# A change to a kernel

A Trainium2 kernel in raw Bass. Each change is traced through the code before it is run; then its result is given, and at the end why.

## The inputs

From the reference program:

~~~python
D_MODEL = 1024
BATCH = 1
SEQ = 256
DEPTH = 1
SSM_EXPAND = 2
D_INNER = SSM_EXPAND * D_MODEL
SSM_HEAD_DIM = 64
SSM_HEADS = D_INNER // SSM_HEAD_DIM
SSM_GROUPS = 4
SSM_STATE = 128
SSM_CONV = 4
SSM_CHUNK = 128
D_CONV = D_INNER + 2 * SSM_GROUPS * SSM_STATE
ATT_HEADS = 16
ATT_HEAD_DIM = 64
ATT_KV_GROUPS = 4
ATT_HPG = ATT_HEADS // ATT_KV_GROUPS
ATT_WIDTH = ATT_HEADS * ATT_HEAD_DIM
KV_WIDTH = ATT_KV_GROUPS * ATT_HEAD_DIM
CMP_BLOCK = 32
CMP_STRIDE = 16
CMP_HIDDEN = 256
SLC_BLOCK = 64
SLC_TOPK = 16
WINDOW = 512
ATT_Q_BLOCK = 64
FORCE_BONUS = 1000.0
N_BRANCH = 2
EPS = 1e-6
NEG_INF = -1e30
IN_SIZES = (D_INNER, D_CONV, SSM_HEADS, ATT_WIDTH, 6 * KV_WIDTH, 3 * ATT_HEADS, ATT_WIDTH, N_BRANCH * D_MODEL)
IN_SPLITS = tuple(int(v) for v in np.cumsum(IN_SIZES)[:-1])
IN_TOTAL = int(sum(IN_SIZES))
kernel_name = 'hybrid_ssd_nsa_griffin_block'
_drawn_inputs = setup_inputs
def setup_inputs(seed: int = 0) -> dict:
    key = jax.random.key(seed)
    ks = jax.random.split(key, 24)
    nl = DEPTH
    def nrm(k, shape, sd):
        return jax.random.normal(k, shape, jnp.float32) * sd
    dt0 = jnp.exp(jax.random.uniform(ks[9], (nl, SSM_HEADS), jnp.float32, math.log(1e-3), math.log(1e-1)))
    fan_cmp = CMP_BLOCK * ATT_HEAD_DIM
    return {
        'x': nrm(ks[0], (BATCH, SEQ, D_MODEL), 1.0),
        'c': nrm(ks[1], (BATCH, D_MODEL), 1.0),
        'w_ada': nrm(ks[2], (nl, D_MODEL, 3 * D_MODEL), 0.5 * D_MODEL ** -0.5),
        'b_ada': nrm(ks[3], (nl, 3 * D_MODEL), 0.01),
        'g_pre': 1.0 + nrm(ks[4], (nl, D_MODEL), 0.05),
        'g_post': 1.0 + nrm(ks[5], (nl, D_MODEL), 0.05),
        'w_in': nrm(ks[6], (nl, D_MODEL, IN_TOTAL), D_MODEL ** -0.5),
        'conv_w': nrm(ks[7], (nl, SSM_CONV, D_CONV), SSM_CONV ** -0.5),
        'conv_b': nrm(ks[8], (nl, D_CONV), 0.01),
        'dt_bias': dt0 + jnp.log(-jnp.expm1(-dt0)),
        'a_log': jnp.log(jax.random.uniform(ks[10], (nl, SSM_HEADS), jnp.float32, 1.0, 16.0)),
        'd_skip': 1.0 + nrm(ks[11], (nl, SSM_HEADS), 0.1),
        'g_ssm_norm': 1.0 + nrm(ks[12], (nl, D_INNER), 0.05),
        'w_ssm_out': nrm(ks[13], (nl, D_INNER, D_MODEL), D_INNER ** -0.5),
        'cmp_pos_k': nrm(ks[14], (nl, CMP_BLOCK, ATT_HEAD_DIM), 0.1),
        'cmp_w1_k': nrm(ks[15], (nl, fan_cmp, CMP_HIDDEN), fan_cmp ** -0.5),
        'cmp_w2_k': nrm(ks[16], (nl, CMP_HIDDEN, ATT_HEAD_DIM), CMP_HIDDEN ** -0.5),
        'cmp_pos_v': nrm(ks[17], (nl, CMP_BLOCK, ATT_HEAD_DIM), 0.1),
        'cmp_w1_v': nrm(ks[18], (nl, fan_cmp, CMP_HIDDEN), fan_cmp ** -0.5),
        'cmp_w2_v': nrm(ks[19], (nl, CMP_HIDDEN, ATT_HEAD_DIM), CMP_HIDDEN ** -0.5),
        'w_nsa_out': nrm(ks[20], (nl, ATT_WIDTH, D_MODEL), ATT_WIDTH ** -0.5),
        'w_out': nrm(ks[21], (nl, D_MODEL, D_MODEL), D_MODEL ** -0.5),
    }
def setup_inputs(seed=0):
    import zlib
    import numpy as np
    out = dict(_drawn_inputs(seed))
    spreads = {}
    factors = {'b_ada': 4.38,
     'conv_b': 8.0,
     'd_skip': 2.923,
     'g_ssm_norm': 2.891,
     'cmp_pos_k': 64.0,
     'cmp_pos_v': 6.157,
     'cmp_w1_k': 5.192,
     'cmp_w2_k': 5.071}
    for name, (base, spread) in spreads.items():
        noise = np.random.default_rng([zlib.crc32(name.encode()), seed]).standard_normal(out[name].shape)
        drawn = base * np.exp(spread * noise) if base else spread * noise
        out[name] = jnp.asarray(drawn.astype(out[name].dtype))
    for name, factor in factors.items():
        out[name] = (out[name] * factor).astype(out[name].dtype)
    return out
~~~

## The kernel

This version passes the check below. Parts that the changes do not touch are left out, as marked.

~~~python
import math
import numpy as np
import concourse.bass as bass
from concourse import mybir
P = 128
SEQ, D_MODEL = 256, 1024
D_INNER, SSM_HEADS, HEAD_DIM, SSM_GROUPS, STATE, CHUNK = 2048, 32, 64, 4, 128, 128
ATT_HEADS, KV_GROUPS, HPG = 16, 4, 4
CMP_BLOCK, CMP_STRIDE, CMP_HIDDEN = 32, 16, 256
N_CMP = (SEQ - CMP_BLOCK) // CMP_STRIDE + 1
EPS = 1e-6
NEG = -1e30
KT = D_MODEL // P
# ... lines 14 to 29 left out
def weight_units():
    units = [("dtg", 0, 0)]
    units += [("b", j, 0) for j in range(4)] + [("c", j, 0) for j in range(4)]
# ... lines 33 to 44 stand in the diff
    return units
UNITS = weight_units()
# ... lines 47 to 49 left out
def schedule():
    after = {}
# ... lines 52 to 59 stand in the diff
        b = 17 + 8 * g
        put(b, ("xt", (g, 0)))
# ... lines 62 to 68 left out
        put(b + 9, ("ssq", g))
        for j in range(TPG + 2):
# ... lines 71 to 99 stand in the diff
    steps = []
    for u in range(len(UNITS)):
# ... lines 102 to 110 left out
SPLIT_IDX, NATIVE_IDX, TILE_IDX = {}, {}, {}
for _u, (_kind, _j, _part) in enumerate(UNITS):
    if _kind in NATIVE:
        NATIVE_IDX[_u] = len(NATIVE_IDX)
    else:
        SPLIT_IDX[_u] = len(SPLIT_IDX)
# ... lines 117 to 123 stand in the diff
    HAPPENS[_s] = _seen.get(_s[0], 0)
# ... lines 125 to 142 left out
    elif _kind in ("z", "za", "w1k", "w1v"):
# ... lines 144 to 156 left out
for _name, _n in (("ident", P), ("ones", P), ("tri", P), ("tri_strict", P), ("mask_sl", P), ("mask_qk", P),
# ... lines 158 to 163 stand in the diff
    ALU, ACT, AX = mybir.AluOpType, mybir.ActivationFunctionType, mybir.AxisListType
    cursor = [(nc.sbuf_base + 63) // 64 * 64]
    def place(name, shape, dt, at=None):
        size = (int(np.prod(shape[1:])) * (2 if dt == bf16 else 4) + 63) // 64 * 64
        off = cursor[0] if at is None else at
        if at is None:
            cursor[0] += size
        return nc.alloc_sbuf_tensor_at(name, shape, dt, offset=off)
# ... lines 172 to 174 left out
    RAW = place("w_raw", [P, RAW_SLOTS, 1024], f32)
# ... lines 176 to 182 left out
    CW = place("conv_half", [P, 120], f32)
    MOD = place("mod", [P, 16], f32)
    AB = place("ada_scale", [P, 16], f32)
    GG = place("gate_times_g", [P, 2, 8], f32)
    GATE = place("att_gate", [P, 2, ATT_HEADS, 3], f32)
    SM = place("softmax_small", [P, 2, 4, 4], f32)
    ys_at = cursor[0]
    F0 = place("dt_gate_T", [P, SEQ], f32)
    DTT = place("dt_gate_tok", [P, 2, P], f32)
    DT = place("dt", [P, 2, SSM_HEADS], f32)
    DTW = place("dt_work", [P, 6, 2, SSM_HEADS], f32)
    ADT4 = place("adt4", [P, 2, 4, SSM_HEADS], f32)
# ... lines 195 to 199 left out
    AEX = place("exp_a_log", [P, SSM_HEADS], f32)
# ... lines 201 to 213 left out
    over_at = cursor[0]
    kb = 1024
    assert over_at + 48 * kb <= 229344, over_at
    ADA = place("w_ada_shift_scale", [P, KT, 2048], f32, at=z_at)
# ... lines 218 to 224 stand in the diff
    BTOK = place("b_tok", [P, 4, STATE], f32, at=q_at + 16 * kb)
# ... lines 226 to 242 left out
    TH = place("tanh_tmp", [P, 2, SEQ], f32, at=over_at + 44 * kb)
    HIDK = place("hid_k_T", [P, 2, 60], f32, at=over_at + 46 * kb)
# ... lines 245 to 255 stand in the diff
    ALK = place("alibi_k", [P, 2, SEQ], bf16, at=over_at + 47 * kb)
    VT = place("v_T", [P, 2, SEQ], f32, at=over_at + 26 * kb)
    OH = place("o_hi", [P, 8, SEQ], f32r, at=h_at)
    OL = place("o_lo", [P, 8, SEQ], f32r, at=h_at + 8 * kb)
    MH = place("merged_hi", [P, 8, SEQ], f32r, at=z_at)
# ... lines 261 to 267 stand in the diff
    def par(name, lo=0, hi=None):
        a, b = PAR[name]
        return PR[:, a + lo:(b if hi is None else a + hi)]
# ... lines 271 to 274 left out
    SB = [nc.alloc_psum_tensor(f"score{i}", [P, 512], f32) for i in range(2)]
    TB = [nc.alloc_psum_tensor(f"small{i}", [P, 512], f32) for i in range(2)]
    YB = [nc.alloc_psum_tensor(f"y{i}", [P, 512], f32) for i in range(2)]
    sems = {}
    def sem(name):
        if name not in sems:
            sems[name] = nc.alloc_semaphore(name)
        return sems[name]
    ada_in = [sem(f"ada_in{k}") for k in range(KT)]
    w_in = [sem(f"w_in{r}") for r in range(RAW_SLOTS)]
    par_in_s, cst_in_s, cst2_in_s, x_in, al_in, al2_in, xr_in, out_done = map(
        sem, ("params_in", "consts_in", "consts2_in", "x_in", "alibi_in", "alibi2_in", "xr_in", "out_done"))
    hi_ready, lo_ready, unit_mm, native_mm = map(sem, ("hi_ready", "lo_ready", "unit_mm", "native_mm"))
    g_free, t_full, t_free, s_full, s_free, y_full, y_free = (
# ... lines 289 to 298 stand in the diff
    mm_done = [sem("mm0"), sem("mm1")]
# ... lines 300 to 307 stand in the diff
    def conv_src(kind, j):
# ... lines 309 to 311 left out
    def wait_small_full(eng, key):
        eng.wait_ge(t_full[T_IDX[key] % 2], T_IDX[key] // 2 + 1)
    def wait_small_out(eng, key):
        eng.wait_ge(t_free[T_IDX[key] % 2], T_IDX[key] // 2 + 1)
    def wait_tile_full(eng, tile):
        u = UNITS.index(tile + (LAST_PART.get(tile[0], 0),))
        if u in SPLIT_IDX:
            eng.wait_ge(unit_mm, SPLIT_IDX[u] + 1)
        else:
            eng.wait_ge(native_mm, NATIVE_IDX[u] + 1)
# ... lines 322 to 326 left out
    def wait_tile_out(eng, tile):
        if tile in out_count:
            eng.wait_ge(g_free[TILE_IDX[tile] % 2], out_count[tile])
        else:
            eng.wait_ge(gated, TH_IDX[tile] + 1)
# ... lines 332 to 336 left out
        kind, j, part = UNITS[u]
# ... lines 338 to 352 left out
    with nc.Block() as block:
        @block.sync
        def _(sp):
# ... lines 356 to 366 left out
            for u in range(2, len(UNITS)):
                if u >= RAW_SLOTS:
                    v = u - RAW_SLOTS
                    if v in SPLIT_IDX:
                        sp.wait_ge(lo_ready, SPLIT_IDX[v] + 1)
# ... lines 372 to 389 stand in the diff
            pe.wait_ge(cst_in_s, 16)
            pe.wait_ge(sqx_done, 1)
            for k in range(KT):
                last = nc.tensor.matmul(YB[0][:, 0:SEQ], cst("ones"), SQX[:, k, :], start=(k == 0), stop=(k == KT - 1))
            last.then_inc(ssx_full, 1)
# ... lines 395 to 409 stand in the diff
                    pe.wait_ge(t_free[n % 2], n // 2)
                return TB[n % 2]
            def end_small(ins, key):
                ins.then_inc(t_full[T_IDX[key] % 2], 1)
            tiles = list(TILE_IDX)
            def weight_unit(u):
                kind, j, part = UNITS[u]
                if kind == "ag":
# ... lines 418 to 426 stand in the diff
                bank = GB[tile % 2]
                if part == 0 and tile >= 2:
# ... lines 429 to 468 left out
            for step in STEPS:
# ... lines 470 to 472 left out
                elif what == "dtT":
# ... lines 474 to 476 left out
                    for c in range(2):
                        last = nc.tensor.transpose(bank[:, P * c:P * c + P], F0[:, P * c:P * c + P], ident)
                    end_small(last, key)
# ... lines 480 to 486 stand in the diff
                                         cst("tri"), start=True, stop=True)
                    last = nc.tensor.matmul(bank[:, 256:256 + SSM_HEADS], cst("tri_strict"), ADT4[:, 0, 0, :],
# ... lines 489 to 600 left out
                    wait_tile_out(pe, ("vw" if i else "vs", 0))
                    wait_tile_out(pe, ("vw" if i else "vs", 1))
# ... lines 603 to 607 left out
                elif what == "cs":
                    key = step + (0,)
                    bank = begin_small(key)
                    for j in (6, 7):
                        wait_tile_out(pe, ("q", j))
                    wait_small_out(pe, ("kcp", 0, 0))
                    for qt in range(2):
                        for h in range(ATT_HEADS):
                            o = 256 * qt + 16 * h
# ... lines 617 to 660 left out
                elif what == "pv":
                    n = Y_IDX[step]
                    bank = YB[n % 2]
                    if n >= 2:
# ... lines 665 to 671 stand in the diff
                        wait_small_out(pe, ("pt", h, 0))
                        wait_small_out(pe, ("pt", h, 1))
                    nc.tensor.matmul(bank[:, 0:SEQ], VC[:, g, i % 2, :], PCT[:, g, :], start=True, stop=False,
                                     skip_group_check=True)
                    for b in range(2):
                        for kt in range(2):
                            for k in range(2):
                                src = PT[:, k, b, 0:SEQ] if kt == 0 else PT[:, k, b, SEQ:SEQ + P]
# ... lines 680 to 692 stand in the diff
                        wait_y_out(pe, ("pv", 7))
# ... lines 694 to 697 left out
        def _(act):
# ... lines 699 to 710 left out
            def read_out(tile):
                if tile is None:
                    return
# ... lines 714 to 721 stand in the diff
                        act.wait_ge(gated, max(v for k, v in TH_IDX.items() if k[0] in CONV and conv_index(*k) == ci - 2) + 1)
                    nc.scalar.activation(ACC[:, ci % 2, :], bank, ACT.Identity, bias=CW[:, 96 + col:97 + col],
                                         scale=CW[:, 4 * col + 3:4 * col + 4]).then_inc(conv_acc, 1)
# ... lines 725 to 740 left out
                elif kind in ("kc", "vc"):
                    nc.scalar.copy(KVC[:, j + 2 * (kind == "vc"), :], bank).then_inc(g_free[t % 2], 1)
                elif kind in ("vs", "vw"):
                    if kind == "vw":
                        wait_small_full(act, ("vt", 0, 0))
                    nc.scalar.copy(VT[:, j, :], bank).then_inc(g_free[t % 2], 1)
                elif kind in ("ks", "kw"):
                    for half in range(2):
                        for dup in range(2):
                            nc.scalar.copy(KH[64 * dup:64 * dup + 64, 2 * j + half, int(kind == "kw"), :],
# ... lines 751 to 755 left out
                elif kind == "mg":
                    nc.scalar.activation(MT[:, j, :], bank, ACT.Tanh, scale=0.5).then_inc(g_free[t % 2], 1)
                elif kind == "nsa":
# ... lines 759 to 765 stand in the diff
            act.wait_ge(x_in, 16)
            nc.scalar.activation(SQX[:], XT[:], ACT.Square).then_inc(sqx_done, 1)
            act.wait_ge(par_in_s, 16)
            nc.scalar.activation(AEX[:], par("a_log"), ACT.Exp).then_inc(a_exp, 1)
# ... lines 770 to 779 stand in the diff
            for n in range(1, AHEAD):
                split_hi(n)
            act.wait_ge(cw_ready, 1)
            done = None
            for step in LATE_STEPS:
# ... lines 785 to 787 left out
                release = t_free[T_IDX[key] % 2] if key in T_IDX else None
# ... lines 789 to 795 left out
                elif what == "dtT":
                    wait_small_full(act, key)
                    nc.scalar.copy(DTT[:], bank[:, 0:2 * P].rearrange("p (c f) -> p c f", c=2)).then_inc(release, 1)
# ... lines 799 to 808 stand in the diff
                    nc.scalar.copy(HI4[:], bank[:, 0:2 * P].rearrange("p (c l) -> p c l", c=2)).then_inc(hi4_done, 1)
# ... lines 810 to 841 left out
                elif what == "ynhi":
                    act.wait_ge(ynf_done, i + 1)
                    nc.scalar.copy(YNH[:, i, :], YT[:, i % 2, :]).then_inc(ynh_done, 1)
                elif what == "hidT":
                    wait_small_full(act, key)
# ... lines 847 to 864 stand in the diff
                                              bank[rows, 0:256].rearrange("p (g d) -> p g d", g=KV_GROUPS))
                    last.then_inc(release, 1)
# ... lines 867 to 887 left out
                elif what == "pt":
                    wait_small_full(act, key)
                    if i >= 2:
                        wait_y_full(act, ("pv", i // 2 - 1))
                    nc.scalar.copy(PT[:, i % 2, :, 0:SEQ], bank[:, :].rearrange("p (b q) -> p b q", b=2)).then_inc(release, 1)
# ... lines 893 to 903 stand in the diff
        def _(dve):
            count = [0]
            def link(ins):
                count[0] += 1
                ins.then_inc(dve_seq, 1)
                dve.wait_ge(dve_seq, count[0])
# ... lines 910 to 923 left out
            def read_out(tile):
# ... lines 925 to 929 left out
                if kind in CONV:
                    ci, col = conv_index(kind, j), conv_src(kind, j)
                    dve.wait_ge(conv_acc, ci + 1)
                    for tap in (2, 1, 0):
                        s = 3 - tap
                        ins = nc.vector.scalar_tensor_tensor(ACC[:, ci % 2, s:SEQ], GB[t % 2][:, 0:SEQ - s],
# ... lines 936 to 953 left out
                    gate(tile, HID[0:60, int(kind == "w1v"), :], GB[t % 2][0:60, 0:CMP_HIDDEN], 60)
                elif kind in ("ks", "kw"):
                    br = int(kind == "kw")
                    for half in range(2):
                        for dup in range(2):
                            dve.wait_ge(kh_done, 8 * br + 4 * j + 4)
                            rows = slice(64 * dup, 64 * dup + 64)
# ... lines 961 to 963 left out
                elif kind == "q":
                    for half in range(2):
                        dve.wait_ge(qh_done, 2 * j + 2)
                        last = nc.vector.scalar_tensor_tensor(QS[64:128, 2 * j + half, :], GB[t % 2][64 * half:64 * half + 64, 0:SEQ],
                                                              HEAD_DIM ** -0.5, QS[0:64, 2 * j + half, :], ALU.mult, ALU.subtract)
# ... lines 969 to 974 stand in the diff
                    if j >= 2:
                        dve.wait_ge(ml_done, j - 1)
# ... lines 977 to 985 left out
            dve.wait_ge(ssx_full, 1)
            nc.vector.tensor_scalar(RX[:, 0, :], YB[0][:, 0:SEQ], 1.0 / D_MODEL, EPS, ALU.mult, ALU.add).then_inc(varx_done, 1)
            dve.wait_ge(rx_done, 1)
# ... lines 989 to 998 stand in the diff
                                        ALU.add).then_inc(h_f32, 1)
                if k >= 1:
                    dve.wait_ge(h_hi, k)
# ... lines 1002 to 1007 left out
            for step in LATE_STEPS:
# ... lines 1009 to 1011 left out
                release = t_free[T_IDX[key] % 2] if key in T_IDX else None
                if what == "gemm":
# ... lines 1014 to 1016 left out
# ... lines 1017 to 1045 stand in the diff
                    nc.vector.tensor_tensor(TP[32:64], acs[32:64], HI4[32:64], ALU.subtract).then_inc(cols_ready, 1)
                    nc.vector.tensor_copy(ST[64:96], HI4[64:96]).then_inc(cols_ready, 1)
                    nc.vector.tensor_tensor(ST[96:128], acs[96:128], HI4[96:128], ALU.subtract).then_inc(cols_ready, 1)
# ... lines 1049 to 1097 left out
                elif what == "cs":
                    wait_small_full(dve, key)
                    dve.wait_ge(cst2_in_s, 16)
                    sc = bank[:, :].rearrange("p (t h j) -> p t h j", t=2, h=ATT_HEADS)
# ... lines 1102 to 1105 left out
                    nc.vector.tensor_tensor(CSW[:], CSW[:], CSM[:, 0].unsqueeze(3).to_broadcast([P, 2, ATT_HEADS, 16]),
# ... lines 1107 to 1113 stand in the diff
                    valid = cst("valid_c").rearrange("p (t j) -> p t j", t=2).unsqueeze(2).to_broadcast([P, 2, ATT_HEADS, 16])
# ... lines 1115 to 1135 left out
                elif what == "pt":
                    key1 = step + (1,)
# ... lines 1138 to 1145 stand in the diff
                elif what == "pv":
                    n = Y_IDX[step]
                    wait_y_full(dve, step)
                    dve.wait_ge(gated, TH_IDX[("za", i)] + 1)
                    nc.vector.tensor_tensor(ZA[:, i, :], ZA[:, i, :], YB[n % 2][:, 0:SEQ], ALU.mult).then_inc(y_free[n % 2], 1)
# ... lines 1151 to 1178 stand in the diff
            def link(ins):
# ... lines 1180 to 1187 stand in the diff
                pool.wait_ge(consts_made, n + 1)
            pool.wait_ge(cst_in_s, 16)
            pool.wait_ge(cst2_in_s, 16)
            nc.gpsimd.tensor_copy(IDB[:], cst("ident")).then_inc(consts_made, 1)
            nc.gpsimd.tensor_copy(MSL[:], cst("mask_sl")).then_inc(consts_made, 1)
            nc.gpsimd.tensor_copy(MQK[:], cst("mask_qk")).then_inc(consts_made, 1)
            def moving_rows(quad):
                for c in range(2):
                    oh = cst("onehot", 4 * quad, 4 * quad + 4).unsqueeze(2).to_broadcast([P, 4, P])
                    nc.gpsimd.tensor_tensor(MV[:, c, :, :], TP[:, c, :].unsqueeze(1).to_broadcast([P, 4, P]), oh,
                                            ALU.mult).then_inc(mv_done, 1)
# ... lines 1199 to 1205 stand in the diff
                    g = i[0]
# ... lines 1207 to 1221 left out
                elif what == "ea":
                    wait_small_out(pool, key)
                    g = i // 2
                    nc.gpsimd.tensor_tensor(CE[:], EA[:], CTT[:, g, CHUNK:SEQ].unsqueeze(1).to_broadcast([P, 4, P]),
# ... lines 1226 to 1248 stand in the diff
    onehot = (i[:, None] % SSM_HEADS == np.arange(SSM_HEADS)[None, :]).astype(f)
# ... lines 1250 to 1300 left out
    for u, (kind, j, part) in enumerate(UNITS):
        if kind in w1:
# ... lines 1303 to 1338 left out
~~~

## The check

Each version is built for the chip and then run in the instruction-level simulator with its race detector on. The run must end, and the outputs must be finite and agree with the reference within bounds. A version can fail by a data race, a semaphore race, a deadlock, NaN or inf, wrong values, a read of memory that it has not written, or a refusal by the build. The simulator fills memory that was never written with NaN and refuses most reads of bytes that still belong to an earlier tile.

## Change 1, to the kernel above

~~~diff
--- before.py
+++ after.py
@@ -33,12 +33,13 @@
     for g in range(SSM_GROUPS):
         units += [("x", TPG * g + j, 0) for j in range(TPG)] + [("z", TPG * g + j, 0) for j in range(TPG)]
     units += [("kc", j, 0) for j in range(2)] + [("vc", j, 0) for j in range(2)]
+    units += [("za", j, 0) for j in range(6)]
+    units += [("za", 6, 0), ("ag", 0, 0), ("za", 7, 0), ("ag", 0, 1)]
     units += [("w1k", 0, part) for part in range(4)] + [("w1v", 0, part) for part in range(4)]
-    for kind in ("ks", "vs", "kw", "vw"):
-        units += [(kind, j, 0) for j in range(2)]
-    for j in range(8):
-        units += [("q", j, 0), ("ag", 0, j)]
-    units += [("za", j, 0) for j in range(8)]
+    for n, kind in enumerate(("ks", "vs", "kw", "vw")):
+        for j in range(2):
+            units += [(kind, j, 0)] + ([("ag", 0, 2 + 2 * n + j)] if n < 3 else [])
+    units += [("q", j, 0) for j in range(8)]
     units += [("mg", j, 0) for j in range(16)]
     units += [("ssm", j, part) for j in range(8) for part in range(2)]
     units += [("nsa", j, 0) for j in range(8)] + [("out", j, 0) for j in range(8)]
@@ -52,8 +53,9 @@
     def put(u, *steps):
         after.setdefault(u, []).extend(steps)
     put(2, ("dtT", 0))
-    put(6, ("acs", 0))
-    put(8, ("bt", 0))
+    put(3, ("dtE", 0))
+    put(4, ("dtL", 0))
+    put(8, ("bt", 0), ("acs", 0))
     put(11, ("cb", 0))
     put(12, ("cb", 1))
     for g in range(SSM_GROUPS):
@@ -71,29 +73,31 @@
             for ahead, name in ((2, "ynlo"), (1, "ynhi"), (0, "yn")):
                 if 0 <= j - ahead < TPG:
                     put(b + 11 + j, (name, TPG * g + j - ahead))
-    put(43, ("blk", 0))
-    put(45, ("blk", 1))
-    put(51, ("hidT", 0))
-    put(54, ("hidT", 1))
-    put(55, ("kcp", 0))
-    put(56, ("vcp", 0))
-    put(58, ("vt", 0))
-    put(62, ("vt", 1))
-    za = UNITS.index(("za", 0, 0))
-    put(za, ("agR", 0))
-    put(za + 1, ("agT", 0))
-    put(za + 1, ("cs", 0))
-    put(za + 3, ("cs2", 0))
-    put(za + 5, ("ct", 0))
-    put(za + 6, ("ct", 1))
+    put(47, ("blk", 1))
+    put(48, ("blk", 0))
+    at = UNITS.index
+    put(at(("w1k", 0, 3)) + 2, ("hidT", 0))
+    put(at(("w1v", 0, 3)) + 2, ("hidT", 1))
+    put(at(("w1v", 0, 3)) + 1, ("kcp", 0))
+    put(at(("w1v", 0, 3)) + 4, ("vcp", 0))
+    put(at(("vs", 1, 0)) + 2, ("vt", 0))
+    put(at(("vw", 1, 0)) + 2, ("vt", 1))
+    put(at(("vs", 0, 0)), ("zero", 0))
+    put(at(("ag", 0, 7)), ("agG", 0))
+    t0 = at(("q", 0, 0)) + 2
+    put(t0 + 7, ("cs", 0))
+    put(t0 + 9, ("cs2", 0))
+    put(t0 + 11, ("ct", 0))
+    put(t0 + 12, ("ct", 1))
     for h in range(ATT_HEADS):
-        put(za + 2 + 2 * h, ("sc", h))
-        put(za + 3 + 2 * h, ("ex", h))
-        put(za + 4 + 2 * h, ("ps", h))
-        put(za + 6 + 2 * h, ("pt", h))
+        put(t0 + 2 * h, ("sc", h))
+        put(t0 + 1 + 2 * h, ("ex", h))
+        put(t0 + 2 + 2 * h, ("ps", h))
+        put(t0 + 4 + 2 * h, ("pt", h))
+    last_h = at(("mg", 15, 0))
     for p in range(ATT_HEADS // 2):
-        put(za + 10 + 4 * p, ("pv", p))
-        put(max(za + 26, za + 11 + 4 * p), ("osp", p))
+        put(max(t0 + 8 + 4 * p, t0 + 13) if p < 2 else t0 + 8 + 4 * p, ("pv", p))
+        put(max(last_h + 3, t0 + 9 + 4 * p), ("osp", p))
     out0 = UNITS.index(("out", 0, 0))
     for m in range(7):
         put(out0 + 1 + m, ("osq", m))
@@ -117,7 +121,7 @@
     if _part == 0 and _kind != "ag":
         TILE_IDX[(_kind, _j)] = len(TILE_IDX)
 SPLIT_UNITS = sorted(SPLIT_IDX)
-T_STEPS = ("dtT", "acs", "bt", "cb", "xt", "ea", "st", "ssq", "hidT", "kcp", "vcp", "vt", "cs", "ct", "pt", "agT")
+T_STEPS = ("dtT", "acs", "bt", "cb", "xt", "ea", "st", "ssq", "hidT", "kcp", "vcp", "vt", "cs", "ct", "pt")
 T_IDX, S_IDX, Y_IDX, HAPPENS = {}, {}, {}, {}
 _seen = {}
 for _s in STEPS:
@@ -158,6 +162,7 @@
                   ("onehot", SSM_HEADS), ("bias_c", 2 * 16 * 16), ("valid_c", 2 * 16)):
     _cst(_name, _n)
 RAW_SLOTS, HI_SLOTS, LO_SLOTS = 4, 4, 4
+FINAL_DVE = 6
 AHEAD = LO_SLOTS - 1
 def build(nc, xT, par_in, cst_in, alibi_q, alibi_k, w_ada1, wpack, out):
     f32, f32r, bf16 = mybir.dt.float32, mybir.dt.float32r, mybir.dt.bfloat16
@@ -218,7 +223,6 @@
     XT = place("x_T", [P, KT, SEQ], f32, at=over_at)
     SQX = place("x_sq", [P, KT, SEQ], f32, at=over_at + 8 * kb)
     RX = place("rstd_x", [P, 2, SEQ], f32, at=over_at + 16 * kb)
-    ROWS = place("ada_rows", [P, 512], f32, at=over_at + 18 * kb)
     XG = place("x_conv_T", [P, 2, TPG, SEQ], f32, at=q_at)
     BTT = place("b_T", [P, 4, SEQ], f32, at=q_at + 8 * kb)
     CTT = place("c_T", [P, 4, SEQ], f32, at=q_at + 12 * kb)
@@ -245,11 +249,11 @@
     KCH = place("k_cmp_hi", [P, KV_GROUPS, 16], f32r, at=over_at + 46 * kb + 512)
     KCL = place("k_cmp_lo", [P, KV_GROUPS, 16], f32r, at=over_at + 46 * kb + 768)
     MT = place("merge_tanh", [P, 16, SEQ], f32, at=over_at)
-    CSW = place("cmp_scores", [P, 2, ATT_HEADS, 16], f32, at=over_at)
-    CSM = place("cmp_small", [P, 3, 2, ATT_HEADS], f32, at=over_at + 2 * kb)
+    CSW = place("cmp_scores", [P, 2, ATT_HEADS, 16], f32, at=ys_at + 4 * kb)
+    CSM = place("cmp_small", [P, 3, 2, ATT_HEADS], f32, at=ys_at + 6 * kb)
     E = place("probs", [P, 2, 2, 384], f32, at=over_at + 16 * kb)
     PT = place("probs_T", [P, 2, 2, 384], f32, at=over_at + 22 * kb)
-    PC = place("cmp_probs", [P, 2, ATT_HEADS, 32], f32, at=over_at + 22 * kb)
+    PC = place("cmp_probs", [P, 2, ATT_HEADS, 32], f32, at=ys_at)
     PCT = place("cmp_probs_T", [P, KV_GROUPS, SEQ], f32, at=over_at + 28 * kb)
     VC = place("v_cmp", [P, KV_GROUPS, 2, P], f32, at=over_at + 32 * kb)
     ALQ = place("alibi_q", [P, ATT_HEADS * SEQ], bf16, at=over_at + 36 * kb)
@@ -261,7 +265,6 @@
     ML = place("merged_lo", [P, 8, SEQ], f32r, at=z_at + 8 * kb)
     MTMP = place("merge_tmp", [P, 2, 2, SEQ], f32, at=over_at + 16 * kb)
     SQO = place("out_sq", [P, 2, SEQ], f32, at=over_at + 20 * kb)
-    ROWS2 = place("ada_gate_rows", [P, 256], f32, at=over_at + 4 * kb)
     RF = place("rstd_out", [P, 2, SEQ], f32, at=over_at + 24 * kb)
     XR = place("x_residual", [P, 8, SEQ], f32, at=over_at + 28 * kb)
     OUT = place("out_T", [P, 8, SEQ], f32, at=q_at - 8 * kb)
@@ -289,10 +292,10 @@
         [sem(f"{n}{b}") for b in range(2)]
         for n in ("g_free", "t_full", "t_free", "s_full", "s_free", "y_full", "y_free"))
     consts_made, zeros = sem("consts_made"), sem("zeros")
-    cw_ready, sqx_done, ssx_full, varx_done, rx_done, ada_full, rows_done, modT_full, h_f32, h_hi, h_ready = map(
-        sem, ("cw_ready", "sqx", "ssx_full", "varx", "rx", "ada_full", "rows", "modT_full", "h_f32", "h_hi_done", "h_ready"))
-    abs_done, dt_exp, dt_u, dt_ln, a_exp, gate_tanh, adt_done, hi4_done, cols_ready = map(
-        sem, ("abs", "dt_exp", "dt_u", "dt_ln", "a_exp", "gate_tanh", "adt", "hi4", "cols_ready"))
+    cw_ready, sqx_done, ssx_full, varx_done, rx_done, ada_full, h_f32, h_hi, h_ready = map(
+        sem, ("cw_ready", "sqx", "ssx_full", "varx", "rx", "ada_full", "h_f32", "h_hi_done", "h_ready"))
+    abs_done, dt_exp, dt_u, dt_ln, dt_inv, a_exp, gate_tanh, adt_done, hi4_done, cols_ready = map(
+        sem, ("abs", "dt_exp", "dt_u", "dt_ln", "dt_inv", "a_exp", "gate_tanh", "adt", "hi4", "cols_ready"))
     conv_acc, th_full, gated = map(sem, ("conv_acc_s", "th_full", "gated"))
     xds_done, mv_done, ce_done, ypre_done, ysq_done, rn_done, ynf_done, ynh_done, yn_done = map(
         sem, ("xds", "mv", "ce", "ypre", "ysq", "rn", "ynf", "ynh", "yn"))
@@ -300,8 +303,9 @@
     blk_done = [sem("blk0"), sem("blk1")]
     kch_done, kh_done, qh_done, cs_sub, cs_exp, pc_done, max_done, p_done, oh_done, o_split = map(
         sem, ("kch", "kh", "qh", "cs_sub", "cs_exp", "pc", "max", "p", "oh", "o_split"))
-    rows2_done, mf_done, mh_done, ml_done, osq_full, varf_done, rf_done, fin_done = map(
-        sem, ("rows2", "mf", "mh", "ml", "osq_full", "varf", "rf", "fin"))
+    gg_done, mf_done, mh_done, ml_done, osq_full, varf_done, rf_done = map(
+        sem, ("gg", "mf", "mh", "ml", "osq_full", "varf", "rf"))
+    fin_done = [sem("fin_vector"), sem("fin_gpsimd")]
     dve_seq, act_seq, pool_seq = sem("dve_seq"), sem("act_seq"), sem("pool_seq")
     def conv_index(kind, j):
         return {"b": j, "c": 4 + j, "x": 8 + j}[kind]
@@ -372,18 +376,18 @@
                     else:
                         sp.wait_ge(native_mm, NATIVE_IDX[v] + 1)
                 sp.dma_start(RAW[:, u % RAW_SLOTS, :], wpack[u]).then_inc(w_in[u % RAW_SLOTS], 16)
-                if u == UNITS.index(("q", 0, 0)):
+                if u == UNITS.index(("vw", 0, 0)):
                     wait_small_full(sp, ("vcp", 0, 0))
-                    sp.wait_ge(zeros, 8)
+                    sp.wait_ge(zeros, 6)
                     sp.dma_start(ALQ[0:6].bitcast(mybir.dt.uint16), alibi_q).then_inc(al_in, 16)
                     sp.dma_start(ALK[0:6].bitcast(mybir.dt.uint16), alibi_k).then_inc(al2_in, 16)
                 if u == UNITS.index(("out", 0, 0)):
                     wait_y_out(sp, ("pv", 7))
                     sp.dma_start(XR[:], xT).then_inc(xr_in, 16)
-            for m in range(8):
-                sp.wait_ge(fin_done, m + 1)
-                sp.dma_start(out[:, m, :], OUT[:, m, :]).then_inc(out_done, 16)
-            sp.wait_ge(out_done, 8 * 16)
+            for m, (who, value) in ((6, (1, 1)), (0, (0, 1)), (2, (0, 2)), (4, (0, 3))):
+                sp.wait_ge(fin_done[who], value)
+                sp.dma_start(out[:, m:m + 2, :], OUT[:, m:m + 2, :]).then_inc(out_done, 16)
+            sp.wait_ge(out_done, 4 * 16)
         @block.tensor
         def _(pe):
             ident = cst("ident")
@@ -395,15 +399,10 @@
             pe.wait_ge(par_in_s, 16)
             for k in range(KT):
                 pe.wait_ge(ada_in[k], 16)
-                for j in range(4):
-                    last = nc.tensor.matmul(SB[0][32 * j:32 * j + 1, :], par("c", k, k + 1), ADA[:, k, 512 * j:512 * j + 512],
-                                            start=(k == 0), stop=(k == KT - 1))
+                for t in range(16):
+                    last = nc.tensor.matmul(SB[0][:, t:t + 1], ADA[:, k, P * t:P * t + P], par("c", k, k + 1),
+                                            start=(k == 0 and t == 0), stop=(k == KT - 1), skip_group_check=True)
             last.then_inc(ada_full, 1)
-            pe.wait_ge(rows_done, 4)
-            pe.wait_ge(zeros, 1)
-            for m in range(4):
-                last = nc.tensor.transpose(SB[1][:, P * m:P * m + P], ROWS[:, P * m:P * m + P], ident)
-            last.then_inc(modT_full, 1)
             def begin_small(key):
                 n = T_IDX[key]
                 if n >= 2:
@@ -418,9 +417,9 @@
                     if part == 0:
                         wait_y_out(pe, ("y", 15))
                     pe.wait_ge(w_in[u % RAW_SLOTS], 16 * (u // RAW_SLOTS + 1))
-                    for q in range(4):
-                        last = nc.tensor.matmul(YB[1][32 * q:32 * q + 1, 0:256], par("c", part, part + 1),
-                                                RAW[:, u % RAW_SLOTS, 256 * q:256 * q + 256], start=(part == 0), stop=(part == KT - 1))
+                    for t in range(KT):
+                        last = nc.tensor.matmul(YB[1][:, t:t + 1], RAW[:, u % RAW_SLOTS, P * t:P * t + P], par("c", part, part + 1),
+                                                start=(part == 0 and t == 0), stop=(part == KT - 1), skip_group_check=True)
                     last.then_inc(native_mm, 1)
                     return
                 tile = TILE_IDX[(kind, j)]
@@ -480,7 +479,7 @@
                 elif what == "acs":
                     key = step + (0,)
                     bank = begin_small(key)
-                    pe.wait_ge(adt_done, 1)
+                    pe.wait_ge(adt_done, 2)
                     pe.wait_ge(cst2_in_s, 16)
                     for c in range(2):
                         nc.tensor.matmul(bank[:, P * c:P * c + P], ADT4[:, c, :, :].rearrange("p r h -> p (r h)"),
@@ -665,7 +664,7 @@
                         pe.wait_ge(y_free[n % 2], n // 2)
                     g = (2 * i) // HPG
                     if i == 0:
-                        pe.wait_ge(rows2_done, 4)
+                        pe.wait_ge(gg_done, 1)
                         wait_small_out(pe, ("ct", 0, 0))
                         wait_small_out(pe, ("ct", 1, 0))
                     for h in (2 * i, 2 * i + 1):
@@ -680,13 +679,6 @@
                                 last = nc.tensor.matmul(bank[64 * k:64 * k + 64, P * kt:SEQ], V[:, b, kt, g, :], src,
                                                         start=False, stop=(b == 1 and kt == 1), skip_group_check=True)
                     last.then_inc(y_full[n % 2], 1)
-                elif what == "agT":
-                    key = step + (0,)
-                    bank = begin_small(key)
-                    pe.wait_ge(rows2_done, 4)
-                    for m in range(2):
-                        last = nc.tensor.transpose(bank[:, P * m:P * m + P], ROWS2[:, P * m:P * m + P], ident)
-                    end_small(last, key)
                 elif what == "osq":
                     if i == 0:
                         wait_y_out(pe, ("pv", 6))
@@ -714,8 +706,7 @@
                 kind, j = tile
                 t = TILE_IDX[tile]
                 bank = GB[t % 2][:, 0:SEQ]
-                if kind != "out" or True:
-                    wait_tile_full(act, tile)
+                wait_tile_full(act, tile)
                 if kind in CONV:
                     ci, col = conv_index(kind, j), conv_src(kind, j)
                     if ci >= 2:
@@ -759,7 +750,8 @@
                     act.wait_ge(mf_done, j + 1)
                     nc.scalar.copy(MH[:, j, :], MTMP[:, j % 2, 1, :]).then_inc(mh_done, 1)
                 elif kind == "out":
-                    nc.scalar.copy(OUT[:, j, :], bank)
+                    act.wait_ge(gg_done, 2)
+                    nc.scalar.mul(OUT[:, j, :], bank, GG[:, 1, j:j + 1])
                     if j >= 2:
                         act.wait_ge(osq_full, j - 1)
                     nc.scalar.activation(SQO[:, j % 2, :], bank, ACT.Square).then_inc(g_free[t % 2], 1)
@@ -770,10 +762,6 @@
             act.wait_ge(varx_done, 1)
             nc.scalar.activation(RX[:, 0, :], RX[:, 0, :], ACT.Sqrt).then_inc(rx_done, 1)
             split_hi(0)
-            act.wait_ge(zeros, 1)
-            act.wait_ge(ada_full, 1)
-            for j in range(4):
-                nc.scalar.copy(ROWS[32 * j:32 * j + 1, :], SB[0][32 * j:32 * j + 1, :]).then_inc(rows_done, 1)
             for k in range(KT):
                 act.wait_ge(h_f32, k + 1)
                 nc.scalar.copy(HH[:, k, :], XT[:, k, :]).then_inc(h_hi, 1)
@@ -799,10 +787,14 @@
                     wait_small_out(act, key)
                     nc.scalar.activation(GATE[:], DTT[:, :, GATE_ROW:GATE_ROW + 48].rearrange("p c (h n) -> p c h n", n=3),
                                          ACT.Tanh, scale=0.5).then_inc(gate_tanh, 1)
+                elif what == "dtE":
                     act.wait_ge(abs_done, 1)
                     nc.scalar.activation(DTW[:, 2], DTW[:, 0], ACT.Exp, scale=-1.0).then_inc(dt_exp, 1)
+                elif what == "dtL":
                     act.wait_ge(dt_u, 1)
                     nc.scalar.activation(DTW[:, 4], DTW[:, 3], ACT.Ln).then_inc(dt_ln, 1)
+                    act.wait_ge(dt_ln, 1)
+                    nc.scalar.activation(DTW[:, 5], DTW[:, 4], ACT.Exp, scale=-1.0).then_inc(dt_inv, 1)
                 elif what == "acs":
                     wait_small_full(act, key)
                     nc.scalar.activation(DS[:], bank[:, 256:256 + SSM_HEADS], ACT.Exp)
@@ -847,18 +839,18 @@
                     if i == 0:
                         nc.scalar.mul(HIDK[:].rearrange("p k n -> p (k n)"), bank[:, 0:120], 0.5).then_inc(release, 1)
                     else:
-                        act.wait_ge(zeros, 2)
+                        act.wait_ge(zeros, 1)
                         for k in range(2):
                             src = bank[:, 60 * k:60 * k + 60].rearrange("p (g j) -> p g j", g=KV_GROUPS).unsqueeze(2)
                             last = nc.scalar.mul(HVR[:, k, :, :, 0:N_CMP], src.to_broadcast([P, KV_GROUPS, 4, N_CMP]), 0.5)
                         last.then_inc(release, 1)
                 elif what == "kcp":
                     wait_small_full(act, key)
-                    act.wait_ge(zeros, 5)
+                    act.wait_ge(zeros, 4)
                     nc.scalar.copy(KCH[:, :, 0:N_CMP], bank[:, 0:60].rearrange("p (g j) -> p g j", g=KV_GROUPS)).then_inc(kch_done, 1)
                 elif what == "vcp":
                     wait_small_full(act, key)
-                    act.wait_ge(zeros, 3)
+                    act.wait_ge(zeros, 2)
                     for hh in range(4):
                         rows = slice(32 * hh, 32 * hh + 32)
                         last = nc.scalar.copy(VC[rows, :, hh // 2, 64 * (hh % 2):64 * (hh % 2) + 64],
@@ -893,11 +885,6 @@
                 elif what == "osp":
                     wait_y_out(act, ("pv", i))
                     nc.scalar.copy(OH[:, i, :], ZA[:, i, :]).then_inc(oh_done, 1)
-                elif what == "agR":
-                    act.wait_ge(zeros, 7)
-                    act.wait_ge(native_mm, NATIVE_IDX[UNITS.index(("ag", 0, KT - 1))] + 1)
-                    for j in range(4):
-                        nc.scalar.copy(ROWS2[32 * j:32 * j + 1, :], YB[1][32 * j:32 * j + 1, 0:256]).then_inc(rows2_done, 1)
             act.wait_ge(varf_done, 1)
             nc.scalar.activation(RF[:, 0, :], RF[:, 0, :], ACT.Sqrt).then_inc(rf_done, 1)
         @block.vector
@@ -969,6 +956,8 @@
                     last.then_inc(g_free[t % 2], 1)
                 elif kind == "ssm":
                     wait_tile_full(dve, tile)
+                    if j == 0:
+                        wait_small_full(dve, ("ct", 1, 0))
                     nc.vector.scalar_tensor_tensor(YS[:, j, :], MT[:, j, :], 1.0, bank, ALU.add, ALU.mult).then_inc(g_free[t % 2], 1)
                 elif kind == "nsa":
                     wait_tile_full(dve, tile)
@@ -989,10 +978,8 @@
             link(nc.vector.reciprocal(RX[:, 1, :], RX[:, 0, :]))
             link(nc.vector.tensor_tensor(XT[:], XT[:], RX[:, 1, :].unsqueeze(1).to_broadcast([P, KT, SEQ]), ALU.mult))
             split_lo(0)
-            dve.wait_ge(modT_full, 1)
-            rows = SB[1][:, :].rearrange("p (m j r) -> p j m r", m=4, j=4)[:, :, :, 0]
-            link(nc.vector.tensor_tensor(MOD[:].rearrange("p (j m) -> p j m", j=4), rows,
-                                         par("b_ada", 0, 16).rearrange("p (j m) -> p j m", j=4), ALU.add))
+            dve.wait_ge(ada_full, 1)
+            link(nc.vector.tensor_tensor(MOD[:], SB[0][:, 0:16], par("b_ada", 0, 16), ALU.add))
             link(nc.vector.scalar_tensor_tensor(AB[:, 0:8], MOD[:, 8:16], 1.0, par("g_pre"), ALU.add, ALU.mult))
             for k in range(KT):
                 nc.vector.tensor_scalar(XT[:, k, :], XT[:, k, :], AB[:, k:k + 1], MOD[:, k:k + 1], ALU.mult,
@@ -1017,29 +1004,9 @@
                     done = finished_tile(i)
                 elif what == "flush":
                     read_out(done)
-                elif what == "dtT":
-                    wait_small_out(dve, key)
-                    x = DTT[:, :, 0:SSM_HEADS]
-                    nc.vector.scalar_tensor_tensor(DTW[:, 0], x, -1.0, x, ALU.mult, ALU.max).then_inc(abs_done, 1)
-                    nc.vector.tensor_scalar(DTW[:, 1], x, 0.0, None, ALU.max)
-                    dve.wait_ge(dt_exp, 1)
-                    nc.vector.tensor_scalar(DTW[:, 3], DTW[:, 2], 1.0, None, ALU.add).then_inc(dt_u, 1)
-                    dve.wait_ge(dt_u, 1)
-                    nc.vector.tensor_scalar(DT[:], DTW[:, 3], 1.0, None, ALU.subtract)
-                    link(nc.vector.reciprocal(DTW[:, 5], DTW[:, 3]))
-                    link(nc.vector.tensor_tensor(DT[:], DTW[:, 2], DT[:], ALU.subtract))
-                    link(nc.vector.tensor_tensor(DT[:], DT[:], DTW[:, 5], ALU.mult))
-                    link(nc.vector.tensor_tensor(DT[:], DT[:], DTW[:, 1], ALU.add))
-                    dve.wait_ge(dt_ln, 1)
-                    link(nc.vector.tensor_tensor(DT[:], DT[:], DTW[:, 4], ALU.add))
-                    dve.wait_ge(a_exp, 1)
-                    link(nc.vector.tensor_tensor(DTW[:, 0], DT[:], AEX[:].unsqueeze(1).to_broadcast([P, 2, SSM_HEADS]), ALU.mult))
-                    nc.vector.tensor_scalar(ADT4[:], DTW[:, 0].unsqueeze(2).to_broadcast([P, 2, 4, SSM_HEADS]), -1.0, None,
-                                            ALU.mult).then_inc(adt_done, 1)
-                    dve.wait_ge(gate_tanh, 1)
-                    nc.vector.tensor_scalar(GATE[:], GATE[:], 0.25, 0.25, ALU.mult, ALU.add)
                 elif what == "acs":
                     dve.wait_ge(hi4_done, 1)
+                    dve.wait_ge(adt_done, 2)
                     dve.wait_ge(consts_made, 7)
                     acs = bank[:, 0:2 * P].rearrange("p (c l) -> p c l", c=2)
                     nc.vector.tensor_copy(TP[0:32], HI4[0:32]).then_inc(cols_ready, 1)
@@ -1107,7 +1074,7 @@
                                             ALU.subtract).then_inc(cs_sub, 1)
                 elif what == "cs2":
                     dve.wait_ge(cs_exp, 1)
-                    dve.wait_ge(zeros, 6)
+                    dve.wait_ge(zeros, 5)
                     link(nc.vector.tensor_reduce(CSM[:, 1], CSW[:], AX.X, ALU.add))
                     link(nc.vector.reciprocal(CSM[:, 2], CSM[:, 1]))
                     nc.vector.tensor_tensor(CSM[:, 0], CSM[:, 2], GATE[:, :, :, 0], ALU.mult)
@@ -1138,8 +1105,6 @@
                     wait_small_full(dve, key1)
                     if i >= 2:
                         wait_y_full(dve, ("pv", i // 2 - 1))
-                    if i < 2:
-                        wait_small_full(dve, ("ct", 1, 0))
                     nc.vector.tensor_copy(PT[:, i % 2, :, SEQ:SEQ + P],
                                           TB[T_IDX[key1] % 2][:, 0:SEQ].rearrange("p (b q) -> p b q", b=2)
                                           ).then_inc(t_free[T_IDX[key1] % 2], 1)
@@ -1151,28 +1116,23 @@
                 elif what == "osp":
                     dve.wait_ge(oh_done, i + 1)
                     nc.vector.tensor_tensor(OL[:, i, :], ZA[:, i, :], OH[:, i, :], ALU.subtract).then_inc(o_split, 1)
-                elif what == "agT":
-                    wait_small_full(dve, key)
-                    rows = bank[:, 0:2 * P].rearrange("p (m j r) -> p j m r", m=2, j=4)[:, :, :, 0]
-                    nc.vector.tensor_tensor(GG[:, 0, :].rearrange("p (j m) -> p j m", j=4), rows,
-                                            par("b_ada", 16, 24).rearrange("p (j m) -> p j m", j=4), ALU.add).then_inc(release, 1)
-                    wait_small_out(dve, key)
-                    link(nc.vector.tensor_tensor(GG[:, 1, :], GG[:, 0, :], par("g_post"), ALU.mult))
+                elif what == "agG":
+                    dve.wait_ge(native_mm, NATIVE_IDX[UNITS.index(("ag", 0, KT - 1))] + 1)
+                    nc.vector.tensor_tensor(GG[:, 0, :], YB[1][:, 0:KT], par("b_ada", 16, 24), ALU.add).then_inc(gg_done, 1)
+                    dve.wait_ge(gg_done, 1)
+                    nc.vector.tensor_tensor(GG[:, 1, :], GG[:, 0, :], par("g_post"), ALU.mult).then_inc(gg_done, 1)
             dve.wait_ge(osq_full, 8)
             nc.vector.tensor_scalar(RF[:, 0, :], YB[0][:, 0:SEQ], 1.0 / D_MODEL, 4.0 * EPS, ALU.mult, ALU.add).then_inc(varf_done, 1)
             dve.wait_ge(rf_done, 1)
-            link(nc.vector.reciprocal(RF[:, 1, :], RF[:, 0, :]))
+            nc.vector.reciprocal(RF[:, 1, :], RF[:, 0, :]).then_inc(rf_done, 1)
+            dve.wait_ge(rf_done, 2)
             dve.wait_ge(xr_in, 16)
             wait_tile_out(dve, ("out", 6))
             wait_tile_out(dve, ("out", 7))
-            for m in range(9):
-                if m < 8:
-                    nc.vector.scalar_tensor_tensor(OUT[:, m, :], OUT[:, m, :], GG[:, 1, m:m + 1], RF[:, 1, :], ALU.mult,
-                                                   ALU.mult).then_inc(dve_seq, 1)
-                    count[0] += 1
-                if m >= 1:
-                    dve.wait_ge(dve_seq, count[0] - (1 if m < 8 else 0))
-                    nc.vector.tensor_tensor(OUT[:, m - 1, :], OUT[:, m - 1, :], XR[:, m - 1, :], ALU.add).then_inc(fin_done, 1)
+            for m in range(0, FINAL_DVE, 2):
+                r = RF[:, 1, :].unsqueeze(1).to_broadcast([P, 2, SEQ])
+                link(nc.vector.tensor_tensor(OUT[:, m:m + 2, :], OUT[:, m:m + 2, :], r, ALU.mult))
+                nc.vector.tensor_tensor(OUT[:, m:m + 2, :], OUT[:, m:m + 2, :], XR[:, m:m + 2, :], ALU.add).then_inc(fin_done[0], 1)
         @block.gpsimd
         def _(pool):
             made = [0]
@@ -1180,8 +1140,6 @@
                 made[0] += 1
                 ins.then_inc(pool_seq, 1)
                 pool.wait_ge(pool_seq, made[0])
-            nc.gpsimd.memset(ROWS[:], 0.0).then_inc(zeros, 1)
-            pool.wait_ge(zeros, 1)
             for n, (ap, value) in enumerate(((ST[0:64].bitcast(f32), 1.0), (TP[64:128], -1.0), (ONZ[0:64].bitcast(f32), 1.0),
                                              (ONZ[64:128].bitcast(f32), 0.0))):
                 nc.gpsimd.memset(ap, value).then_inc(consts_made, 1)
@@ -1199,7 +1157,28 @@
             for step in STEPS:
                 what, i = step
                 key = step + (0,)
-                if what == "acs":
+                if what == "dtT":
+                    wait_small_out(pool, key)
+                    x = DTT[:, :, 0:SSM_HEADS]
+                    link(nc.gpsimd.tensor_scalar(DTW[:, 1], x, 0.0, None, ALU.max))
+                    link(nc.gpsimd.tensor_scalar(DTW[:, 0], DTW[:, 1], 2.0, None, ALU.mult))
+                    nc.gpsimd.tensor_tensor(DTW[:, 0], DTW[:, 0], x, ALU.subtract).then_inc(abs_done, 1)
+                    pool.wait_ge(gate_tanh, 1)
+                    nc.gpsimd.tensor_scalar(GATE[:], GATE[:], 0.25, 0.25, ALU.mult, ALU.add).then_inc(adt_done, 1)
+                    pool.wait_ge(dt_exp, 1)
+                    nc.gpsimd.tensor_scalar(DTW[:, 3], DTW[:, 2], 1.0, None, ALU.add).then_inc(dt_u, 1)
+                    pool.wait_ge(dt_u, 1)
+                    link(nc.gpsimd.tensor_scalar(DT[:], DTW[:, 3], 1.0, None, ALU.subtract))
+                    link(nc.gpsimd.tensor_tensor(DT[:], DTW[:, 2], DT[:], ALU.subtract))
+                    pool.wait_ge(dt_inv, 1)
+                    link(nc.gpsimd.tensor_tensor(DT[:], DT[:], DTW[:, 5], ALU.mult))
+                    link(nc.gpsimd.tensor_tensor(DT[:], DT[:], DTW[:, 1], ALU.add))
+                    link(nc.gpsimd.tensor_tensor(DT[:], DT[:], DTW[:, 4], ALU.add))
+                    pool.wait_ge(a_exp, 1)
+                    link(nc.gpsimd.tensor_tensor(DTW[:, 0], DT[:], AEX[:].unsqueeze(1).to_broadcast([P, 2, SSM_HEADS]), ALU.mult))
+                    nc.gpsimd.tensor_scalar(ADT4[:], DTW[:, 0].unsqueeze(2).to_broadcast([P, 2, 4, SSM_HEADS]), -1.0, None,
+                                            ALU.mult).then_inc(adt_done, 1)
+                elif what == "acs":
                     pool.wait_ge(cols_ready, 4)
                     moving_rows(0)
                 elif what == "xt" and i[1] == 0:
@@ -1226,23 +1205,29 @@
                                             ALU.mult).then_inc(ce_done, 1)
                     if i + 1 < QUADS:
                         moving_rows(i + 1)
-                elif what == "blk" and i == 0:
+                elif what == "blk" and i == 1:
                     nc.gpsimd.memset(HVR[:], 0.0).then_inc(zeros, 1)
-                elif what == "blk":
                     compress_blocks(pool, nc.gpsimd, 1)
+                    pool.wait_ge(blk_done[0], 16)
                     nc.gpsimd.memset(VC[:], 0.0).then_inc(zeros, 1)
                     nc.gpsimd.memset(KCH[:].bitcast(f32), 0.0).then_inc(zeros, 1)
                     nc.gpsimd.memset(KCL[:].bitcast(f32), 0.0).then_inc(zeros, 1)
-                elif what == "vt" and i == 0:
-                    wait_small_full(pool, ("vcp", 0, 0))
+                elif what == "zero":
                     wait_y_full(pool, ("y", 15))
                     wait_y_full(pool, ("y", 14))
-                    pool.wait_ge(yn_done, 16)
                     nc.gpsimd.memset(PC[:], 0.0).then_inc(zeros, 1)
-                    nc.gpsimd.memset(ROWS2[:], 0.0).then_inc(zeros, 1)
+                    wait_small_full(pool, ("vcp", 0, 0))
                     pool.wait_ge(gated, TH_IDX[("w1v", 0)] + 1)
                     nc.gpsimd.memset(ALK[:], 0.0)
                     nc.gpsimd.memset(ALQ[:], 0.0).then_inc(zeros, 1)
+            pool.wait_ge(rf_done, 2)
+            pool.wait_ge(xr_in, 16)
+            wait_tile_out(pool, ("out", 6))
+            wait_tile_out(pool, ("out", 7))
+            r = RF[:, 1, :].unsqueeze(1).to_broadcast([P, KT - FINAL_DVE, SEQ])
+            link(nc.gpsimd.tensor_tensor(OUT[:, FINAL_DVE:KT, :], OUT[:, FINAL_DVE:KT, :], r, ALU.mult))
+            nc.gpsimd.tensor_tensor(OUT[:, FINAL_DVE:KT, :], OUT[:, FINAL_DVE:KT, :], XR[:, FINAL_DVE:KT, :],
+                                    ALU.add).then_inc(fin_done[1], 1)
 def host_constants():
     f = np.float32
     i = np.arange(P)
~~~

### Trace

1. The hunks in order.
 - `weight_units`: `za` moves to before `w1k`. The `ag` units are spread over `za`, `ks`, `vs` and `kw`. `q` follows `vw`.
 - `schedule`: new steps `dtE`, `dtL`, `zero`, `agG`. `acs`, `blk`, `hidT`, `kcp`, `vcp`, `vt`, `cs`, `cs2`, `ct` and `pv` are re-placed.
 - `T_STEPS` loses `agT`. `FINAL_DVE` is new. `ROWS` and `ROWS2` are gone. `CSW`, `CSM` and `PC` move to `ys_at`.
 - Semaphores: `rows_done`, `modT_full`, `rows2_done` out; `dt_inv`, `gg_done`, a two-element `fin_done` in; `zeros` is renumbered.
 - sync: the alibi load moves to `vw` 0, and the output goes in four pairs.
 - PE: ada and `ag` become column matmuls in `SB[0]` and `YB[1]`. `acs` waits for 2. `pv` waits on `gg_done`.
 - ACT: `out` is scaled by `GG`; `dtT` is split; `agR` goes.
 - DVE: `dtT` goes; `agG` arrives; `ssm` waits on `ct`; `pt` loses its wait on `ct`; the final loop is pairwise.
 - Pool: the dt arithmetic, memset order, and the final two output tiles.

2. Unit numbers in the new list: `dtg` 0, `b` 1-4, `c` 5-8, `x`/`z` 9-40, `kc`/`vc` 41-44, `za` 0-5 at 45-50, `za` 6 at 51, `ag` part 0 at 52, `za` 7 at 53, `ag` part 1 at 54, `w1k` 55-58, `w1v` 59-62, `ks` 0 at 63, the remaining `ag` parts at 64-74, `vw` 75-76, `q` 77-84, `mg` 85-100, `ssm` 101-116. So `t0` is 79 and `last_h` is 100.

3. Do the column matmuls accumulate correctly? `start=(k == 0 and t == 0)` clears the bits of bank `SB[0]` once over all four quadrants. At k=0, t=1 the bit of column 1 is clear, so the write overwrites. At k=1 it adds, and k=7 is the last. This is the first of the two idioms that the Trainium skill gives in "PSUM — Partial Sum Buffer" for groups sharing a bank, with disjoint columns. `YB[1]` works the same with parts 0 to 7. DVE reads columns 0-15 after `ada_full`, and `YB[1][:, 0:KT]` after the `native_mm` wait for the last `ag`. Closed.

4. Does the dt chain on Pool still give softplus? max = max(x,0), `2*max - x` = |x|, e = exp(-|x|), u = 1+e, inv = exp(-ln u), and the sum is (e-(u-1))*inv + max + ln u, as before. ACT produces `dt_exp` in `dtE` and `dt_inv` in `dtL`, and neither precedes what it waits for. `adt_done` is raised twice by Pool, for `GATE` and then `ADT4`. PE and DVE wait for 2, which needs both. Closed.

5. `zeros` now counts HVR 1, VC 2, KCH 3, KCL 4, PC 5, ALQ 6. The waits are `hidT` 1 ≥ 1, `vcp` ≥ 2, `kcp` ≥ 4, `cs2` ≥ 5 and sync ≥ 6. Each covers the buffer it uses, and ALK precedes ALQ on Pool. Closed.

6. Is the `ys_at` overlay safe? `PC` takes 4 KiB, `CSW` 2 KiB, `CSM` 384 bytes, over `F0`, `DTT`, `DT`, `DTW`, `ADT4` and tensors on left-out lines. The `PC` memset waits `y_full` for `y` 15 and 14. `YS` at `ssm` 0 waits `wait_small_full(dve, ("ct", 1, 0))`, after the PE has read `PC`. The printed uses close; the readers on left-out lines cannot be checked.

7. `blk` 1 on Pool now waits `blk_done[0]`, which the later step `blk` 0 produces. Its issuing engine is on left-out lines, so nothing is decided there.

8. Do the moved attention steps fit their rings? The placements are `pt` h at `t0 + 4 + 2h`, `cs` at `t0 + 7`, `ct` at `t0 + 11` and `t0 + 12`, and `pv` p at `max(t0 + 8 + 4p, t0 + 13)` for p < 2. With t0 = 79: `pt` 0 at 83, `pt` 1 at 85, `cs` at 86, `pt` 2 at 87, `pt` 3 at 89, `ct` 0 at 90, `ct` 1 and `pt` 4 at 91, `pv` 0 and `pv` 1 at 92. In the version before, `za` was 77, `pt` 2 at `za + 10` = 87 and `pv` 0 also at `za + 10` = 87, ahead of `pt` 3 at 89. So `pv` 0 has moved behind `pt` 3.

9. What does `pt` 2 need in order to leave its bank? On ACT: `if i >= 2: wait_y_full(act, ("pv", i // 2 - 1))` before the copy that does `then_inc(release, 1)`. For i = 2 that is `pv` 0. On DVE the same wait, `wait_y_full(dve, ("pv", i // 2 - 1))`, stands before the copy from `TB[T_IDX[key1] % 2]` that increments `t_free`. The wait protects `PT[:, i % 2]`, which has two slots: `pt` 2 overwrites slot 0, which `pv` 0 reads. Both tiles of `pt` 2 therefore stay in PSUM until the PE completes `pv` 0.

10. Can the PE reach `pv` 0? Each `pt` step uses two keys, `("pt", h, 0)` and `("pt", h, 1)`, as `pv` itself shows with its two `wait_small_out` calls. `TB` has two banks, indexed by `T_IDX[key] % 2`. `begin_small` does `pe.wait_ge(t_free[n % 2], n // 2)`, so entry n needs entry n-2 evacuated. After `pt` 2 its two consecutive entries occupy both banks. No other T step lies between 87 and 89: `cs` is at 86, `cs2` at 88 is not in `T_STEPS`, and `ct` 0 starts at 90.

11. At 89 the PE starts `pt` 3, whose first entry needs the bank of `("pt", 2, 0)`. Its release waits on `y_full` of `pv` 0, which the PE issues only at 92. The PE blocks on `pt` 3; ACT and DVE block on `pv` 0. The PE code of `pt` lies on left-out lines, but the ring it must use is fixed by `T_IDX`, `begin_small` and the two release semaphores.

12. Could something else break the cycle? A different wait value would be needed for slot reuse, and both printed waits use `i // 2 - 1` = 0. Even if `pt` 3 were passed, `ct` 0 at 90 needs a `TB` bank too, and `pv` 0 waits on both `ct` outputs, so the same banks are needed before `pv` 0. The reordering of `LATE_STEPS` concerns ACT and DVE only; the PE follows `STEPS`, built from `after` in unit order. Lines 102-110 are unseen, but nothing printed moves `pv` forward. Followed to a failure.

13. Remaining places. In the old `pt`, `wait_small_full(dve, ("ct", 1, 0))` for i < 2 guarded `PC` under `PT`. `PC` has moved, so dropping it is consistent. `VT` at over_at + 26 KiB is under `PT`, but PE `vt` 1 at 78 precedes `pt` 0, whose `t_full` the copies wait on. Closed.

14. Final stage: `rf_done` is 1 from ACT and 2 from DVE after the first is waited. `fin_done[0]` reaches 3 for pairs 0, 2, 4, and `fin_done[1]` reaches 1 for pair 6. The output waits 4 × 16, matching four DMAs. Pool reads only SBUF here. Closed.

15. Ranking: the `pv` 0 placement meets a cyclic wait among PE, ACT and DVE on every schedule, before any output exists. The overlay and `blk` questions are only possible, on unseen lines. The forecast is a deadlock at `pt` 3, with `pt` 2 undrained in both `TB` banks.

Verdict before the run: it deadlocks (chance of passing: 5 in 100).

### Result

The version deadlocked.

~~~text
DeadlockException: Deadlock detected!
simulate(): machine quiescent with 7 timeline(s) still parked — deadlock:
  Core 0: PE waits for DVE, DVE waits for PE.
  Core 0: PE is stuck at I-3265 (EventSemaphore, just before kernel.py:652): p (Sem182) is 12 and must be >= 16. DVE I-6835 (TensorScalarPtr, kernel.py:1102) would add 1, but comes 4 instructions after I-6828, where DVE is stuck; 51 more instructions would add to it.
  Core 0: DVE is stuck at I-6828 (TensorCopy, kernel.py:1108): y_full0 (Sem134) is 8 and must be >= 9. PE I-3411 (Matmult, kernel.py:679) would add 1, but comes 127 instructions after I-3265, where PE is stuck; 3 more instructions would add to it.
  Core 0: ACT is stuck at I-5547 (TensorCopy, kernel.py:884): y_full0 (Sem134) is 8 and must be >= 9. PE I-3411 (Matmult, kernel.py:679) would add 1, but comes 127 instructions after I-3265, where PE is stuck; 3 more instructions would add to it.
  Core 0: PL is stuck at I-7482 (EventSemaphore, just before kernel.py:1228): rf (Sem191) is 0 and must be >= 2. ACT I-5911 (Activation, kernel.py:889) would add 1, but comes 235 instructions after I-5547, where ACT is stuck; 1 more instruction would add to it.
  Core 0: SP is stuck at I-343 (DMACopy, kernel.py:378): lo_ready (Sem121) is 76 and must be >= 77. DVE I-6845 (TensorTensor, kernel.py:902) would add 1, but comes 11 instructions after I-6828, where DVE is stuck; 40 more instructions would add to it.
~~~

## Trying a fix

Steps 8 to 11 found it: `pv` 0, moved behind `pt` 3, is the Matmult at 679 that ACT and DVE await at `pt` 2 (`y_full0` 8 of 9). PE is at p 12 of 16, likely for `pt` 3, before any bank wait. The `ct` steps must come earlier too.

~~~diff
--- before.py
+++ after.py
@@ -86,8 +86,8 @@
     put(at(("ag", 0, 7)), ("agG", 0))
     t0 = at(("q", 0, 0)) + 2
-    put(t0 + 7, ("cs", 0))
-    put(t0 + 9, ("cs2", 0))
-    put(t0 + 11, ("ct", 0))
-    put(t0 + 12, ("ct", 1))
+    put(t0 + 6, ("cs", 0))
+    put(t0 + 7, ("cs2", 0))
+    put(t0 + 8, ("ct", 0))
+    put(t0 + 8, ("ct", 1))
     for h in range(ATT_HEADS):
         put(t0 + 2 * h, ("sc", h))
@@ -97,5 +97,5 @@
     last_h = at(("mg", 15, 0))
     for p in range(ATT_HEADS // 2):
-        put(max(t0 + 8 + 4 * p, t0 + 13) if p < 2 else t0 + 8 + 4 * p, ("pv", p))
+        put(t0 + 8 + 4 * p, ("pv", p))
         put(max(last_h + 3, t0 + 9 + 4 * p), ("osp", p))
     out0 = UNITS.index(("out", 0, 0))
~~~

At unit 87 the order becomes `ct` 0, `ct` 1, `pt` 2, `pv` 0, so `pv` 0 precedes `pt` 3 and needs nothing behind the blocked copies. `pv` 1 likewise precedes `pt` 5. The new risk is `cs` at 85, one unit behind `q` 7, whose readout likely falls in step 85. The unseen `LATE_STEPS` order and later stages that the deadlock hid, such as the output and `ys_at` overlay, remain open. Chance of passing: 77 in 100.

The patched version passed the check.

The patched version passes (not run on a chip), so the new order of `cs`, `cs2`, `ct` and `pv` removes the cycle: a cure that leaves the rest of the change in place. The two hunks were not tested apart. The change's unit gaps between `cs` and `ct` 1 are given up: 85, 86 and 87 instead of 86 to 91. That PE stood at `pt` 3, and when `q` 7 is read out, were guesses at left-out lines. The order given for unit 87 leaves out `ps` 3 and `sc` 4, which are put between `pt` 2 and `pv` 0; what they wait for is on left-out lines too.

## Why change 1 failed

A slot-reuse wait needs the step it waits for to be issued before anything on the producing engine that needs work queued behind that wait. That step must need none of that work itself: `pv` 0 waits for both `ct` outputs, so `ct` had to move with it. The rule follows from the two-slot `PT` and in-order engines. Before the change `ct` at 82 and 83 and `pv` 0 at 87 kept it.

A chip would hang too: the Trainium skill, in "Debugging Trainium Hangs", names unsatisfiable semaphore waits as a cause of hangs.

The trace in hindsight. The forecast was right; steps 8 and 9 decided it.

Step 11 has the bank of `("pt", 2, 0)` hold PE. That need is real, but it is not the wait that stopped PE. The message shows PE parked on p, which DVE owes behind its `pt` 2 copy. The bank wait could not be met either, but the order of the two waits inside PE's `pt` is on left-out lines.

The doubt in step 7 was settled as far as hanging goes by the first run: Pool got past `blk_done[0]` to its final `rf` wait. The overlay doubt of step 6 stayed open there; the patched version ran to the end with no fault reported on it.

To carry over. When steps of an in-order schedule are moved, check for each slot-reuse wait that the step it waits for is issued before any step on the producing engine that needs work queued behind that wait, and that it needs none of that work itself: here `pv` 0 before `pt` 3, with `ct` before `pt` 2.
